# A change to a kernel

A Trainium2 kernel in raw Bass. Each change is traced through the code before it is run; then its result is given, and at the end why.

## The inputs

From the reference program:

~~~python
D_MODEL = 1024
BATCH = 1
SEQ = 512
DEPTH = 1
D_MIX = D_MODEL
MLA_HEADS = 4
MLA_NOPE = 128
MLA_ROPE = 64
MLA_QK = MLA_NOPE + MLA_ROPE
MLA_V = 128
MLA_Q_LORA = 384
MLA_KV_LORA = 256
DIFF_HEADS = 4
DIFF_DQK = 64
DIFF_DV = 2 * DIFF_DQK
IN_MLA = MLA_Q_LORA + MLA_KV_LORA + MLA_ROPE
IN_DIFF_Q = DIFF_HEADS * 2 * DIFF_DQK
IN_DIFF_V = DIFF_HEADS * DIFF_DV
IN_COLS = IN_MLA + 2 * IN_DIFF_Q + IN_DIFF_V
ROPE_THETA = 10000.0
Q_BLOCK = 128
RMS_EPS = 1e-6
PEER_HEADS = 8
PEER_NKEYS = 128
PEER_EXPERTS = PEER_NKEYS * PEER_NKEYS
PEER_DK_HALF = 128
PEER_TOPK = 16
PEER_CHUNK = 128
ADA_INIT = 0.2
DEPTH_2 = 2
N_A_LAYERS = DEPTH_2 // 2
N_B_LAYERS = DEPTH_2 - N_A_LAYERS
EPS = 1e-6
EXPAND = 2
CONV_D = EXPAND * D_MODEL
CONV_WIDTH = 3
N_HEADS = 16
HEAD_DIM = D_MODEL // N_HEADS
N_KV_GROUPS = 4
HEADS_PER_GROUP = N_HEADS // N_KV_GROUPS
ATTN_D = N_HEADS * HEAD_DIM
KV_D = N_KV_GROUPS * HEAD_DIM
N_BRANCH = 3
N_KV_STREAMS = 6
ROT_DIM = HEAD_DIM // 4
CMP_BLOCK = 32
def setup_inputs(seed=0):
    out = dict(first_inputs(seed))
    for name, value in second_inputs(seed + 1).items():
        if name != "x":
            out[name + "_2"] = value
    return out
def setup_inputs(seed=0):
    import zlib
    import numpy as np
    out = dict(_drawn_inputs(seed))
    spreads = {}
    factors = {'norm1_g': 8.0,
     'mla_q_lat_g': 8.0,
     'mla_w_q_up': 3.76,
     'mla_kv_lat_g': 8.0,
     'mla_q_g': 8.0,
     'mla_k_g': 8.0,
     'diff_q_g': 8.0,
     'diff_k_g': 8.0,
     'diff_lq1': 62.761,
     'diff_lk1': 6.235,
     'diff_lq2': 5.731,
     'diff_lk2': 2.947,
     'diff_subln_g': 8.0,
     'norm2_g': 8.0,
     'a_norm_2': 5.342,
     'kv_norm_2': 64.0,
     'cmp_pos_k_2': 58.207,
     'cmp_pos_v_2': 30.624,
     'b_norm_2': 64.0,
     'final_norm_2': 29.814}
    for name, (base, spread) in spreads.items():
        noise = np.random.default_rng([zlib.crc32(name.encode()), seed]).standard_normal(out[name].shape)
        drawn = base * np.exp(spread * noise) if base else spread * noise
        out[name] = __import__('jax').numpy.asarray(drawn.astype(out[name].dtype))
    for name, factor in factors.items():
        out[name] = (out[name] * factor).astype(out[name].dtype)
    return out
~~~

## The kernel

This version passes the check below. Parts that the changes do not touch are left out, as marked.

~~~python
from contextlib import ExitStack
import numpy as np
import concourse.bass as bass
from concourse import mybir
ALU = mybir.AluOpType
ACT = mybir.ActivationFunctionType
F32 = mybir.dt.float32
F32R = mybir.dt.float32r
U32 = mybir.dt.uint32
HI_BITS = 0xFFFFF000
AX_X = mybir.AxisListType.X
P = 128
S = 512
TB = S // P
D = 1024
DC = D // P
# ... lines 17 to 22 left out
PEER_H, NKEYS, TOPK = 8, 128, 16
HP = PEER_H * 2
HK = PEER_H * TOPK
CONV_D = 2048
CC = CONV_D // P
NSA_H, GROUPS, HD = 16, 4, 64
CMP_BLOCK, CMP_STRIDE, CMP_HID = 32, 16, 256
NCMP = S // CMP_STRIDE - 1
NCP = NCMP + 1
CMP_PAIRS = CMP_BLOCK // 2
SLC_BLOCK, N_SELECT, WINDOW = 64, 16, 512
assert S // SLC_BLOCK <= N_SELECT and WINDOW >= S
ARENA = 23040
# ... lines 36 to 43 stand in the diff
                  ("b_norm", 8), ("final", 8), ("q_lat", 3), ("kv_lat", 2), ("q_nope", 1), ("q_pe", 1),
                  ("k_nope", 1), ("k_pe", 1), ("dq", 1), ("dk", 1), ("subln", 1), ("conv", 48),
                  ("lam_q", 2), ("lam_k", 2)):
    COLS[_name] = (_at, _at + _n)
    _at += _n
NCOLS = _at
EPS_N = (D, Q_LORA, KV_LORA, P, 64)
CONSTS = {}
_at = 0
for _name, _n in (("ident", P), ("ones", P), ("ones64", P), ("rot64", P), ("rot16", P), ("iota", P),
                  ("mask", P), ("cos", S), ("sin", S),
                  ("cmp_add", TB * NCP), ("cmp_mul", TB * NCP), ("eps", len(EPS_N))):
# ... lines 56 to 58 left out
class Line:
    def __init__(self, sem, chained):
        self.sem, self.chained, self.count, self.steps, self.waited = sem, chained, 0, [], {}
    def wait(self, *marks):
        for sem, value in marks:
            if self.waited.get(sem.name, 0) < value:
                self.waited[sem.name] = value
                self.steps.append(lambda e, s=sem, v=value: e.wait_ge(s, v))
    def do(self, emit, *marks, alone=False):
        self.wait(*marks)
        if self.chained and self.count and not alone:
            self.wait((self.sem, self.count))
        self.count += 1
        self.steps.append(lambda e: emit(e).then_inc(self.sem, 1))
        return self.sem, self.count
    @property
    def last(self):
        return self.sem, self.count
    def run(self, engine):
        for step in self.steps:
            step(engine)
class Ring:
    def __init__(self, items):
        self.items, self.idle = items, [(k, ()) for k in range(len(items))]
    def take(self):
        assert self.idle, "no buffer is free"
        k, marks = self.idle.pop(0)
        return k, self.items[k], marks
    def free(self, k, *marks):
        self.idle.append((k, marks))
def skewed(tasks):
    active = []
    for task in tasks:
        active.insert(0, task)
        active = [x for x in active if next(x, "ended") != "ended"]
    while active:
        active = [x for x in active if next(x, "ended") != "ended"]
def build(nc, ins, out):
    ctx = ExitStack()
    with ctx:
        def sem(name):
# ... lines 100 to 106 stand in the diff
        act_r = sb("act_r", [P, 2, DC, S], F32R)
        weights_r = sb("weights_r", [P, AHEAD + 1, 2, SLOT], F32R)
        mask_mem = sb("mask_mem", [P, 2, S])
        whole_mem = sb("whole_mem", [P, 2, S])
        ring_mem = sb("ring_mem", [P, SLOTS, SLOT])
        mod = sb("mod", [P, 48])
        silu_c = sb("silu_c", [P, DC])
# ... lines 114 to 119 left out
        arena = sb("arena", [P, ARENA])
        arena_r = nc.alloc_sbuf_tensor_at("arena_r", [P, ARENA], F32R, offset=nc.lookup_mloc(arena).addr)
        banks_mem = ctx.enter_context(nc.psum_tensor("banks", [P, 8, 512], F32))
        def const(name):
            a, b = CONSTS[name]
            return consts[:, a:b]
# ... lines 126 to 128 left out
        pe = Line(sem("pe_done"), False)
        dve = Line(sem("dve_done"), True)
        act_e = Line(sem("act_done"), False)
        pool = Line(sem("pool_done"), True)
        sync = Line(sem("sync_unused"), False)
        slot_sems = [sem(f"slot{k}_loaded") for k in range(SLOTS)]
        slot_loads = [0] * SLOTS
        slots = Ring([ring_mem[:, k, :] for k in range(SLOTS)])
        banks = Ring([banks_mem[:, k, :] for k in range(8)])
        rstds = Ring([rstd_mem[:, k, :] for k in range(3)])
# ... lines 139 to 141 left out
        wholes = Ring([whole_mem[:, k, :] for k in range(2)])
        act_hl = [(act_r[:, 0, c, :], act_r[:, 1, c, :]) for c in range(DC)]
        squares = Ring([sq_mem[:, k, :] for k in range(2)])
        def load(dst, src, s, n, *marks):
            sync.wait(*marks)
            sync.steps.append(lambda e: e.dma_start(dst, src).then_inc(s, 16))
            return s, 16 * n
        def fetch(src):
            k, tile, freed = slots.take()
            n = src.shape[1]
            slot_loads[k] += 1
            return k, tile[:, 0:n], load(tile[:, 0:n], src, slot_sems[k], slot_loads[k], *freed)
        def fence(*lines):
            for line in lines or (pe, dve, act_e, pool, sync):
                line.wait(*[x.last for x in (pe, dve, act_e, pool) if x is not line and x.count])
        def eps_col(n):
            return const("eps")[:, EPS_N.index(n):EPS_N.index(n) + 1]
        def mm(out_, pairs, *marks, start=True, stop=True):
            def emit(e):
                for n, (a, b) in enumerate(pairs):
                    last = e.matmul(out_, a, b, start=start and n == 0, stop=stop and n == len(pairs) - 1)
                return last
            return pe.do(emit, *marks)
        def split(src, hi, lo, ready, freed=()):
            for at in range(0, src.shape[1], S):
                piece = slice(at, min(at + S, src.shape[1]))
                n = piece.stop - at
                tk, mask, mask_freed = masks.take()
                x, top, hi_, lo_ = src[:, piece], mask[:, 0:n], hi[:, piece], lo[:, piece]
                masked = dve.do(lambda e, x=x, top=top: e.tensor_single_scalar(
                    top.bitcast(U32), x.bitcast(U32), HI_BITS, ALU.bitwise_and), *ready, *mask_freed, alone=True)
                hi_done = act_e.do(lambda e, hi_=hi_, top=top: e.activation(hi_, top, ACT.Copy), masked, *freed)
                lo_done = dve.do(lambda e, lo_=lo_, x=x, top=top: e.tensor_tensor(lo_, x, top, ALU.subtract),
                                 masked, *freed, alone=True)
                masks.free(tk, hi_done, lo_done)
            return hi_done, lo_done
        def fetch_split(src, ring):
            k, raw, loaded = fetch(src)
            n = src.shape[1]
            rk, r, freed = ring.take()
            hi, lo = r[:, 0, 0:n], r[:, 1, 0:n]
# ... lines 183 to 191 stand in the diff
                prepared.append(fetch_split(plan.pop(0), splits))
        def next_split():
            prepare(AHEAD + 1)
            return prepared.pop(0)
        def three(w, x):
            return [(w[0], x[0]), (w[0], x[1]), (w[1], x[0])]
        def linear_whole(src, kc, acts, ready):
            k, w, loaded = fetch(src)
            b, bank, freed = banks.take()
            w = w.rearrange("p (c n) -> p c n", c=kc)
            done = mm(bank, [(w[:, c, :], acts[c]) for c in range(kc)], loaded, *freed, *ready)
            slots.free(k, done)
            return b, bank, done
        def linear(n_chunks, acts, ready):
            b, bank, freed = banks.take()
            for n in range(n_chunks):
                k, w, made = next_split()
                w = [x.rearrange("p (c n) -> p c n", c=DC) for x in w]
                for c in range(DC):
                    first, last = n + c == 0, (n, c) == (n_chunks - 1, DC - 1)
                    done = mm(bank, three([x[:, c, :] for x in w], acts[n * DC + c]), *made, *freed,
                              *ready[n * DC + c], start=first, stop=last)
                splits.free(k, done)
            return b, bank, done
        def linear_tokens(n_chunks, per, acts, ready):
            got = [banks.take() for _ in range(TB)]
            done = None
            for s_ in range(n_chunks):
                k, w, made = next_split()
                w = [x.rearrange("p (c n) -> p c n", c=per) for x in w]
                for tb in range(TB):
                    rows = slice(tb * P, (tb + 1) * P)
# ... lines 224 to 238 left out
        def rstd_of(b, bank, done, n):
            k, r, r_freed = rstds.take()
# ... lines 241 to 243 left out
            m2 = dve.do(lambda e: e.tensor_tensor(newton, r, r, ALU.mult), m, *n_freed)
# ... lines 245 to 247 left out
            made = dve.do(lambda e: e.tensor_tensor(r, r, newton, ALU.mult))
# ... lines 249 to 252 left out
        def apply_norm(gain, shift, k, r, made):
            marks = []
            for c in range(DC):
                wk, whole, w_freed = wholes.take()
# ... lines 257 to 260 left out
                both = split(whole, *act_hl[c], (m,))
# ... lines 262 to 275 left out
        def rope_stages(rings, parts, x, rot, cos, sin, ready, out_marks):
# ... lines 277 to 279 left out
            ck, tc, tc_freed = cos_ring.take()
            made = pool.do(lambda e: e.tensor_tensor(tc, x, cos, ALU.mult), ready, *tc_freed)
            yield
            sk, ts, ts_freed = sin_ring.take()
            m = dve.do(lambda e: e.tensor_tensor(ts, bank, sin, ALU.mult), turned, *ts_freed, alone=True)
            banks.free(b, m)
            for dst, rows in parts:
                m2 = dve.do(lambda e, dst=dst, rows=rows: e.tensor_tensor(dst, tc[rows, :], ts[rows, :], ALU.add),
                            made, m, alone=True)
# ... lines 289 to 291 left out
        s_x, s_cols, s_consts = sem("x_loaded"), sem("cols_loaded"), sem("consts_loaded")
# ... lines 293 to 296 left out
        at = 0
        for name, n, factor in (("norm1", 8, D ** 0.5), ("norm2", 8, D ** 0.5), ("a_norm", 8, D ** 0.5),
# ... lines 299 to 307 left out
            dve.do(lambda e, g=g, name=name, n=n, f=factor: e.tensor_scalar(g, col(name, 0, n), f, None, ALU.mult),
                   cols_in)
            at += n
        silu_done = act_e.do(lambda e: e.activation(silu_c[:, :], col("c", 0, 8), ACT.Silu), cols_in)
        def modulation(first, n):
            b, bank, freed = banks.take()
            for j in range(first, first + n):
                k, w, loaded = fetch(ins["ada_w"][j])
# ... lines 316 to 324 left out
        def modulated_gain(dst, scale_at):
            return dve.do(lambda e: e.scalar_tensor_tensor(dst, mod[:, scale_at:scale_at + 8], 1.0, dst,
                                                           ALU.add, ALU.mult))
        x_squares = squares_of([res[:, c, :] for c in range(DC)], const("ones"), (x_in, consts_in))
# ... lines 329 to 331 left out
        act_e.wait(gain_ready)
        dve.wait(gain_ready)
        h_ready = apply_norm(spans["norm1"], mod[:, 0:8], *x_rstd)
        pos = [0]
        def view(n, *dims):
            a = arena[:, pos[0]:pos[0] + n]
            pos[0] += n
# ... lines 339 to 346 stand in the diff
        k_nope = view(4 * S, 4, S)
        k_pe = view(2 * S, 2, S)
        v_mla = view(TB * S, TB, S)
        q_diff = view(4 * S, 4, S)
        k_diff = view(8 * S, 8, S)
        v_diff = view(TB * S, TB, S)
        head_end = pos[0]
        lat = view(3 * S, 3, S)
        normed_ring = Ring([view(S) for _ in range(4)])
        rope_rings = Ring([view(S) for _ in range(3)]), Ring([view(S) for _ in range(2)])
        halves = (slice(0, 64), slice(64, 128))
# ... lines 358 to 362 left out
        rope64 = (const("rot64"), const("cos"), const("sin"))
        def latent(n, gain):
            before = (pe.last, dve.last)
            for c in range(n):
                b, bank, done = linear(1, act_hl, h_ready)
                m = act_e.do(lambda e, c=c, bank=bank: e.activation(lat[:, c, :], bank, ACT.Copy), done, *before)
                banks.free(b, m)
            k, r, made = rstd_of(*squares_of([lat[:, c, :] for c in range(n)], const("ones"), (m,)), n * P)
# ... lines 371 to 374 left out
        def normed_head(make, dst, ones, n, gain):
            b, bank, done = make()
            yield
# ... lines 378 to 400 left out
        for tb in range(TB):
# ... lines 402 to 414 left out
        got, done = linear_tokens(4, 2, act_hl, h_ready)
        for tb, (b, bank) in enumerate(got):
            banks.free(b, act_e.do(lambda e, tb=tb, bank=bank: e.activation(v_diff[:, tb, :], bank, ACT.Copy), done))
        dve.do(lambda e: e.tensor_tensor(lam[:, 0:2], col("lam_q", 0, 2), col("lam_k", 0, 2), ALU.mult))
        b, bank, freed = banks.take()
        done = mm(bank[:, 0:2], [(const("ones"), lam[:, 0:2])], dve.last, *freed)
# ... lines 421 to 426 left out
        pos[0] = head_end
# ... lines 428 to 430 left out
        def exp_rows(score_pairs, qb):
            w = (qb + 1) * P
            b, bank, freed = banks.take()
            def emit(e):
                for n, (q, k) in enumerate(score_pairs):
                    e.matmul(bank[:, 0:w], q[:, qb * P:w], k[:, 0:w], start=n == 0, stop=False)
                return e.matmul(bank[:, w - P:w], const("ident"), const("mask"), start=False, stop=True)
            scored = pe.do(emit, *freed)
            sk, st, st_freed = stats.take()
# ... lines 440 to 442 left out
            exped = act_e.do(lambda e: e.activation(p[:, 0:w], bank[:, 0:w], ACT.Exp, bias=st[:, 0:1],
                                                    scale=1.0, accum_out=st[:, 1:2]), maxed, *p_freed)
            banks.free(b, exped)
            return pk, p[:, 0:w], sk, st, exped
        def transpose_rows(p, qb, dst, ready, freed, on):
            b, bank, b_freed = banks.take()
            def emit(e):
                for kb in range(qb + 1):
                    last = e.transpose(bank[:, kb * P:(kb + 1) * P], p[:, kb * P:(kb + 1) * P], const("ident"))
                return last
            turned = pe.do(emit, ready, *b_freed)
            src = bank[:, 0:(qb + 1) * P].rearrange("p (k q) -> p k q", q=P)
# ... lines 455 to 461 left out
        def values_mm(out_, v, turned, ready, first, last, *freed):
            def emit(e):
                for kb in range(TB):
                    x = e.matmul(out_[:, kb * P:S], v(kb), turned[:, kb, kb * P:S], start=first and kb == 0,
                                 stop=last and kb == TB - 1)
                return x
# ... lines 468 to 470 left out
        def attend(h, qb):
            hd = h % 4
            if h < MLA_H:
                pk, p, sk, st, exped = exp_rows(
# ... lines 475 to 479 left out
            else:
                pk, p, sk, st, exped = exp_rows([(q_diff[:, hd, :], k_diff[:, 2 * hd, :])], qb)
# ... lines 482 to 486 left out
                m2 = dve.do(lambda e: e.tensor_tensor(st2[:, 3:4], st2[:, 2:3], neg_lam, ALU.mult), b_, alone=True)
# ... lines 488 to 495 left out
            turned, copied = transpose_rows(p, qb, t, m, t_freed, act_e if qb % 2 else dve)
# ... lines 497 to 505 left out
            wk, whole, w_freed = wholes.take()
            if h < MLA_H:
                m = act_e.do(lambda e: e.activation(whole, bank, ACT.Copy), done, *w_freed)
            else:
                yield
                got_ = []
                yield from norm_stages(whole, bank, const("ones"), P, spans["subln"], done, w_freed, got_)
                m = got_[0]
            banks.free(b, m)
            both = split(whole, *act_hl[h], (m,))
            wholes.free(wk, both[1])
            mixed_marks[h] = both
        def modulate(first, n):
            modulation(first, n)
            yield
        tasks, at = [], 16
        for h in range(MLA_H + DIFF_H):
            tasks += [attend(h, qb) for qb in range(TB)]
            tasks.append(modulate(at, 4))
            at += 4
        assert at == 48
        skewed(tasks)
        mod_ready = dve.last
        def project_back(per, acts_, ready, gate):
            for n in range(DC):
                b, bank, done = linear(per, acts_, ready)
                g = gate[:, n:n + 1] if gate is not None else 1.0
                m = dve.do(lambda e, n=n, bank=bank, g=g: e.scalar_tensor_tensor(
                    res[:, n, :], bank, g, res[:, n, :], ALU.mult, ALU.add), done, alone=True)
                banks.free(b, m)
            return m
        x1 = project_back(1, act_hl, mixed_marks, mod[:, 16:24])
        modulated_gain(spans["norm2"], 32)
        fence(act_e, dve)
        dve.wait(dve.last)
        h2_ready = norm_model(spans["norm2"], mod[:, 24:32], (x1, mod_ready))
        fence()
        s_tables = sem("tables_loaded")
# ... lines 544 to 560 stand in the diff
        fpos = view(HK, PEER_H, TOPK).bitcast(U32)
        part_u = view(HK, PEER_H, TOPK).bitcast(U32)
        part = view(HK, PEER_H, TOPK)
# ... lines 564 to 585 stand in the diff
            p4 = picked.rearrange("p (h k b) -> p h k b", h=PEER_H, k=TOPK)
            flat = part.rearrange("p h k -> p (h k)").unsqueeze(2).broadcast_to([P, HK, TOPK])
            dve.do(lambda e: e.tensor_tensor(p3, flat, iota16.unsqueeze(1).broadcast_to([P, HK, TOPK]), ALU.is_equal))
            lists = topi.rearrange("p (h two) k -> p h two k", two=2)[:, :, half, :]
# ... lines 590 to 627 stand in the diff
            g3 = gij[:, 0, :].rearrange("p (h k) -> p h k", h=PEER_H)
            dve.do(lambda e: e.tensor_reduce(gsum, g3, AX_X, ALU.add), exped)
# ... lines 630 to 692 stand in the diff
            return [arena_r[:, base + k * 2 * width:base + (k + 1) * 2 * width].rearrange("p (s t) -> p s t", s=2)
# ... lines 694 to 709 stand in the diff
            for c in range(DC):
                b, bank, freed = banks.take()
                for i in range(i0, i0 + EG):
                    (_, coef, ready), (_, w, made) = coef_split[i], v_split[i]
                    done = mm(bank, three([x[:, c * P:(c + 1) * P] for x in w], coef), *ready, *made, *freed,
                              start=i == i0, stop=i == i0 + EG - 1)
# ... lines 716 to 744 stand in the diff
        fence()
        dve.wait(dve.last)
        h_ready = norm_model(spans["a_norm"], None, (dve.last,))
        conv_y = arena_r[:, 0:2 * CC * S].rearrange("p (s c t) -> p s c t", s=2, c=CC)
        conv_hl = [(conv_y[:, 0, c, :], conv_y[:, 1, c, :]) for c in range(CC)]
        conv_marks = []
        pos[0] = 2 * CC * S
        padded = Ring([view(S + 2) for _ in range(2)])
        work = Ring([view(S) for _ in range(8)])
        for k in range(2):
            pool.do(lambda e, k=k: e.memset(padded.items[k][:, 0:2], 0.0))
        dve.wait(pool.last)
        for n in range(CC):
            got = [linear(1, act_hl, h_ready) for _ in ("c", "u", "b", "z")]
            (bc, c_bank, c_done), (bu, u_bank, u_done), (bb, b_bank, b_done), (bz, z_bank, z_done) = got
            wc, c_sb, c_freed = work.take()
            m = act_e.do(lambda e, c_sb=c_sb, c_bank=c_bank: e.activation(c_sb, c_bank, ACT.Copy), c_done, *c_freed)
            banks.free(bc, m)
            vk, vp, v_freed = padded.take()
            m = dve.do(lambda e, vp=vp, c_sb=c_sb, u_bank=u_bank: e.tensor_tensor(vp[:, 2:S + 2], c_sb, u_bank,
                                                                                ALU.mult), m, u_done, *v_freed)
# ... lines 766 to 770 left out
            wt, acc, a_freed = work.take()
            dve.do(lambda e, acc=acc, vp=vp, n=n: e.tensor_scalar(acc, vp[:, 0:S], col("conv", n), None, ALU.mult),
                   *a_freed)
            for k in (1, 2):
                m = dve.do(lambda e, acc=acc, vp=vp, n=n, k=k: e.scalar_tensor_tensor(
                    acc, vp[:, k:k + S], col("conv", k * CC + n), acc, ALU.mult, ALU.add))
# ... lines 777 to 781 left out
            both = split(acc, *conv_hl[n], (m,))
# ... lines 783 to 786 left out
        dve.wait(x3)
        kv_ready = norm_model(spans["kv_norm"], None, (x3,))
        pos[0] = 0
# ... lines 790 to 804 left out
        s_pos, s_w2 = sem("pos_loaded"), sem("w2_loaded")
# ... lines 806 to 815 left out
        for which in range(2):
            for g in range(GROUPS):
# ... lines 818 to 821 left out
                m2 = dve.do(lambda e, t=t, g=g, bank=bank: e.tensor_copy(t[64:128, g, 0:S - 1], bank[64:128, 1:S]),
# ... lines 823 to 825 left out
        pool.wait(tables_in)
        dve.wait(tables_in)
# ... lines 828 to 838 left out
        skewed([rotated_keys(which, m_, dst) for which, dst in enumerate((k_slc, k_win)) for m_ in range(2)])
        got, done = linear_tokens(4, 2, act_hl, kv_ready)
        for tb, (b, bank) in enumerate(got):
            banks.free(b, act_e.do(lambda e, tb=tb, bank=bank: e.activation(v_sw[:, tb, :], bank, ACT.Copy), done))
        for which in range(2):
# ... lines 844 to 846 left out
            for hc in range(2):
                b, bank, freed = banks.take()
                b2, bank2, freed2 = banks.take()
                def emit(e, which=which, hc=hc, bank=bank, bank2=bank2, w1v=w1v):
                    for l in range(CMP_PAIRS):
                        e.matmul(bank[:, 0:1], w1v[l // 4][:, l % 4, hc * P:(hc + 1) * P],
                                 pe_cols[:, which * 16 + l:which * 16 + l + 1], start=l == 0, stop=l == CMP_PAIRS - 1)
                    for l in range(CMP_PAIRS):
                        a = 2 * l
                        last = e.matmul(bank2[:, 0:P].rearrange("p (g n) -> p g n", g=GROUPS),
                                        w1v[l // 4][:, l % 4, hc * P:(hc + 1) * P],
                                        strm[which][:, :, a:a + CMP_STRIDE * (NCP - 1) + 1:CMP_STRIDE],
                                        start=l == 0, stop=l == CMP_PAIRS - 1)
                    return last
# ... lines 861 to 870 left out
        b, bank, freed = banks.take()
        done = mm(bank[:, 0:P], [(w2[:, hc, 0:P], hidden[:, hc, :]) for hc in range(2)], m, w2_in, *freed)
# ... lines 873 to 881 left out
        b, bank, freed = banks.take()
        def emit(e, bank=bank):
            for g in range(GROUPS):
                for hc in range(2):
                    last = e.matmul(bank[:, g * HD:(g + 1) * HD], hidden_v[:, hc * GROUPS + g, :], w2[:, hc, P:P + HD], start=hc == 0,
                                    stop=hc == 1)
            return last
        done = pe.do(emit, m4, *freed)
        for g in range(GROUPS):
            for i in range(GROUPS):
                rows = slice(i * NCP, (i + 1) * NCP)
# ... lines 893 to 897 left out
        pos[0] = after_kv
# ... lines 899 to 909 left out
        for tb in range(TB):
            rows = slice(tb * P, (tb + 1) * P)
# ... lines 912 to 924 left out
        for qb in range(TB):
            b, bank, freed = banks.take()
            def emit(e, qb=qb, bank=bank):
                for c in range(DC):
                    for j in range(2):
                        g = 2 * (c // 4) + j
                        n = g * 4 + c % 4
                        last = e.matmul(bank[:, n * NCP:(n + 1) * NCP], q_raw[:, c, qb * P:(qb + 1) * P],
                                        kcmp[:, g, :], start=True, stop=True)
                return last
            done = pe.do(emit, q_ready, dve.last, *freed)
            s3 = bank.rearrange("p (h n) -> p h n", n=NCP)
            wide = [P, NSA_H, NCP]
# ... lines 938 to 953 left out
            def emit(e, bank=bank):
                for g in range(GROUPS):
                    last = e.transpose(bank[:, g * P:(g + 1) * P],
                                       cmp_p[:, 4 * g:4 * g + 4, :].rearrange("p h n -> p (h n)"), const("ident"))
                return last
# ... lines 959 to 966 left out
        skewed([rotated_queries(c) for c in range(DC)])
# ... lines 968 to 972 left out
        def nsa_attend(c, j, qb, branch):
# ... lines 974 to 976 left out
            pk, p, sk, st, exped = exp_rows([(q_rot[:, c, :], keys_[:, g, :])], qb)
            yield
            gate = gates4[:, qb, g * 4 + i, branch + 1:branch + 2]
# ... lines 980 to 987 left out
            turned, copied = transpose_rows(p, qb, t[branch], m, t_freed, act_e if branch else dve)
# ... lines 989 to 996 left out
            marks = [nsa[q, br] for q in range(TB) for br in range(2)]
# ... lines 998 to 1014 left out
        skewed([nsa_attend(c, j, qb, branch) for c in range(DC) for j in range(2) for qb in range(TB)
                for branch in range(2)])
# ... lines 1017 to 1020 left out
        pos[0] = 0
        result = view(DC * S, DC, S)
        k, r, made = rstd_of(*squares_of([res[:, c, :] for c in range(DC)], const("ones"), (x4,)), D)
        s_out = sem("out_stored")
# ... lines 1025 to 1027 left out
        sync.wait(stored)
        with nc.Block() as block:
            @block.sync
            def _(e):
                sync.run(e)
            @block.tensor
            def _(e):
                pe.run(e)
            @block.vector
            def _(e):
                dve.run(e)
            @block.scalar
            def _(e):
                act_e.run(e)
            @block.gpsimd
            def _(e):
# ... lines 1044 to 1051 left out
def make_consts():
# ... lines 1053 to 1062 left out
    pos = np.arange(S, dtype=np.float32)
# ... lines 1064 to 1087 left out
def lay_out(a):
# ... lines 1089 to 1111 left out
    for name, one, two in (("lam_q", "diff_lq1", "diff_lq2"), ("lam_k", "diff_lk1", "diff_lk2")):
# ... lines 1113 to 1119 left out
    w_in = np.concatenate([w[:, o0:o1], kpe, kpe, w[:, :o0], w[:, o2:o4]], axis=1)
# ... lines 1121 to 1134 left out
    pos = [g[n].reshape(CMP_PAIRS, P).T for n in ("cmp_pos_k_2", "cmp_pos_v_2")]
    w2k, w2v = (g[n].reshape(2, P, HD).transpose(1, 0, 2) for n in ("cmp_w2_k_2", "cmp_w2_v_2"))
    a_w_in = chunked(g["a_w_in_2"][0]).reshape(4, CC, P, -1)[[1, 2, 0, 3]].transpose(1, 0, 2, 3).reshape(4 * CC, P, -1)
    w_out = chunked(g["a_w_out_2"][0]).reshape(DC, P, 2, -1).transpose(0, 2, 1, 3).reshape(2 * DC, P, -1)
# ... lines 1139 to 1167 left out
def kernel(**inputs):
# ... lines 1169 to 1172 left out
    ins = {k[3:]: nc.dram_tensor(k, list(v.shape), F32, kind="ExternalInput").ap() for k, v in arrays.items()}
# ... lines 1174 to 1177 left out
~~~

## The check

Each version is built for the chip and then run in the instruction-level simulator with its race detector on. The run must end, and the outputs must be finite and agree with the reference within bounds. A version can fail by a data race, a semaphore race, a deadlock, NaN or inf, wrong values, a read of memory that it has not written, or a refusal by the build. The simulator fills memory that was never written with NaN and refuses most reads of bytes that still belong to an earlier tile. The race detector takes semaphore waits and drains, with what follows from them, as order. Queue order serves between TensorE's matmuls and transposes, except in the row-tile case below; on another engine it does not order a compute instruction's write after an earlier compute instruction's read, whatever the distance. It also counts as data races, when nothing orders them, two engines on one PSUM bank and 32-partition quadrant, reads included; two matmuls from different row tiles of one tiling mode into one bank and quadrant; and two Pool instructions in which different Q7 cores both read or both write the same 16 partitions, the cores being counted from each operand's start partition. A wait on an engine's compute instruction covers its earlier compute instructions. Most reads of SBUF or PSUM bytes last written under another tensor's name are refused, padding included.

## Change 1, to the kernel above

~~~diff
--- before.py
+++ after.py
@@ -36,8 +36,10 @@
 SLOT = 1024
 SLOTS = 4
 AHEAD = 2
-GT = 64
+GT = 32
 EG = 4
+STASHED = [i for i in range(96) if i % 2]
+STASH_EVERY = 5
 COLS = {}
 _at = 0
 for _name, _n in (("c", 8), ("ada_b", 48), ("norm1", 8), ("norm2", 8), ("a_norm", 8), ("kv_norm", 8),
@@ -100,7 +102,8 @@
             return ctx.enter_context(nc.semaphore(name))
         def sb(name, shape, dt=F32):
             return ctx.enter_context(nc.sbuf_tensor(name, shape, dt))
-        gates_dram = nc.dram_tensor("gates_scratch", [NKEYS, P, S], F32, kind="Internal").ap()
+        gates_dram = nc.dram_tensor("gates_scratch", [S // GT, P, NKEYS * GT], F32, kind="Internal").ap()
+        gelus_dram = nc.dram_tensor("gelus_scratch", [len(STASHED), P, S], F32, kind="Internal").ap()
         consts = sb("consts", [P, NCONSTS])
         cols = sb("cols", [P, NCOLS])
         res = sb("res", [P, DC, S])
@@ -183,9 +186,11 @@
             made = split(raw, hi, lo, (loaded,), freed)
             slots.free(k, made[1])
             return rk, (hi, lo), made
-        plan = [ins[name][i] for name in ("w_in", "w_dv", "w_out", "peer_q", "peer_u", "a_w_in", "a_w_out",
-                                          "w_kvc", "w_kvs", "w_vsw", "w_gates", "b_q", "b_z", "b_w_out")
-                for i in range(ins[name].shape[0])]
+        plan = [ins[name][i] for name in ("w_in", "w_dv", "w_out", "peer_q") for i in range(ins[name].shape[0])]
+        plan += [ins["peer_u"][i] for i in STASHED]
+        plan += [ins["peer_u"][i] for i in range(NKEYS) if i not in STASHED]
+        plan += [ins[name][i] for name in ("a_w_in", "a_w_out", "w_kvc", "w_kvs", "w_vsw", "w_gates", "b_q", "b_z",
+                                           "b_w_out") for i in range(ins[name].shape[0])]
         prepared = []
         def prepare(n):
             while len(prepared) < n and plan:
@@ -339,8 +344,9 @@
             assert pos[0] <= ARENA, pos[0]
             if len(dims) == 2:
                 return a.rearrange("p (a b) -> p a b", a=dims[0])
-            if len(dims) == 3:
-                return a.rearrange("p (a b c) -> p a b c", a=dims[0], b=dims[1])
+            if len(dims) >= 3:
+                names = "abcd"[:len(dims)]
+                return a.rearrange(f"p ({' '.join(names)}) -> p {' '.join(names)}", **dict(zip(names, dims)))
             return a
         q_nope = view(4 * S, 4, S)
         q_pe = view(2 * S, 2, S)
@@ -544,17 +550,9 @@
         a = CONSTS["cos"][0]
         tables_in = load(consts[:, a:a + 2 * S], ins["tables2"], s_tables, 1)
         pos[0] = 0
-        peer_q = view(HP * S, HP, S)
-        g_t = view(S)
-        i_t = view(S)
-        j_t = view(S)
-        after_q = pos[0]
-        keys = view(HP * P, HP, P)
-        top_s = view(HP * P, HP, P)
-        replaced = view(P)
-        sums_b = view(256)
-        topv = view(HP * TOPK, HP, TOPK)
-        topi_u = view(HP * TOPK, HP, TOPK).bitcast(U32)
+        g_t, i_t, j_t = (view(S) for _ in range(3))
+        topv = view(TB * HP * TOPK, TB * HP, TOPK)
+        topi_u = view(TB * HP * TOPK, TB * HP, TOPK).bitcast(U32)
         topi = view(HP * TOPK, HP, TOPK)
         cand = view(PEER_H * 256, PEER_H, 256)
         fv = view(HK, PEER_H, TOPK)
@@ -564,22 +562,73 @@
         picked = view(HK * TOPK)
         gij = view(3 * HK, 3, HK)
         gsum = view(PEER_H)
+        hot_j = Ring([view(4 * P, 4, P) for _ in range(3)])
+        hot_raw = Ring([view(4 * P, 4, P) for _ in range(2)])
+        hot_i = Ring([view(4 * P, 4, P) for _ in range(3)])
+        stash_ring = Ring([view(S) for _ in range(3)])
+        stage_at = pos[0]
+        stages = Ring([view(GT * P, P, GT) for _ in range(2)])
+        pos[0] = stage_at
+        keys = view(HP * P, HP, P)
+        query_ring = Ring([view(S) for _ in range(2)])
+        score_ring = Ring([view(S) for _ in range(3)])
+        def top16(rows, ready):
+            steps = (lambda e, v, i, x: e.max(v[:, 0:8], x),
+                     lambda e, v, i, x: e.max_index(i[:, 0:8], v[:, 0:8], x),
+                     lambda e, v, i, x: e.match_replace(x, v[:, 0:8], x, -3e38),
+                     lambda e, v, i, x: e.max(v[:, 8:16], x),
+                     lambda e, v, i, x: e.max_index(i[:, 8:16], v[:, 8:16], x))
+            marks = [ready] * len(rows)
+            for step in steps:
+                marks = [dve.do(lambda e, row=row, step=step: step(e, *row), mark, alone=True)
+                         for row, mark in zip(rows, marks)]
+            return marks[-1]
         s_keys = sem("keys_loaded")
         keys_in = load(keys.rearrange("p a b -> p (a b)"), ins["keys"], s_keys, 1)
-        for hp in range(HP):
-            b, bank, done = linear(1, act_hl, h2_ready)
-            if hp % 2:
-                m = dve.do(lambda e, hp=hp, bank=bank: e.tensor_copy(peer_q[:, hp, :], bank), done, alone=True)
-            else:
-                m = act_e.do(lambda e, hp=hp, bank=bank: e.activation(peer_q[:, hp, :], bank, ACT.Copy), done)
-            banks.free(b, m)
-        q_marks = (dve.last, act_e.last)
-        def top16(vals, idx, src, scratch):
-            dve.do(lambda e: e.max(vals[:, 0:8], src))
-            dve.do(lambda e: e.max_index(idx[:, 0:8], vals[:, 0:8], src))
-            dve.do(lambda e: e.match_replace(scratch, vals[:, 0:8], src, -3e38))
-            dve.do(lambda e: e.max(vals[:, 8:16], scratch))
-            return dve.do(lambda e: e.max_index(idx[:, 8:16], vals[:, 8:16], scratch))
+        def best_keys(hp):
+            b, q_bank, done = linear(1, act_hl, h2_ready)
+            qk, q, q_freed = query_ring.take()
+            copied = act_e.do(lambda e: e.activation(q, q_bank, ACT.Copy), done, *q_freed)
+            banks.free(b, copied)
+            yield
+            b, bank, freed = banks.take()
+            def emit(e):
+                for tb in range(TB):
+                    rows = slice(tb * P, (tb + 1) * P)
+                    last = e.matmul(bank[:, rows], q[:, rows], keys[:, hp, :], start=True, stop=True)
+                return last
+            done = pe.do(emit, copied, keys_in, *freed)
+            query_ring.free(qk, done)
+            sk, scores, s_freed = score_ring.take()
+            copied = act_e.do(lambda e: e.activation(scores, bank, ACT.Copy), done, *s_freed)
+            banks.free(b, copied)
+            yield
+            m = top16([(topv[:, tb * HP + hp, :], topi_u[:, tb * HP + hp, :], scores[:, tb * P:(tb + 1) * P])
+                       for tb in range(TB)], copied)
+            score_ring.free(sk, m)
+        skewed([best_keys(hp) for hp in range(HP)])
+        stash_sems = [sem(f"stash{k}_stored") for k in range(3)]
+        stash_stores = [0] * 3
+        stash_todo, stash_at, unfinished = list(STASHED), {}, []
+        def store(dst, src, s, n):
+            act_e.wait(act_e.last)
+            act_e.steps.append(lambda e: e.dma_start(dst, src).then_inc(s, 16))
+            return s, 16 * n
+        def finish_stash():
+            if unfinished:
+                i, b, bank, done = unfinished.pop()
+                k, a, freed = stash_ring.take()
+                m = act_e.do(lambda e: e.activation(a, bank, ACT.Gelu), done, *freed)
+                banks.free(b, m)
+                stash_stores[k] += 1
+                stash_at[i] = store(gelus_dram[STASHED.index(i)], a, stash_sems[k], stash_stores[k])
+                stash_ring.free(k, stash_at[i])
+        def stash_next():
+            if stash_todo:
+                i = stash_todo.pop(0)
+                new = (i, *linear(1, act_hl, h2_ready))
+                finish_stash()
+                unfinished.append(new)
         iota16 = const("iota")[:, 0:TOPK]
         def pick(dst, half):
             p3 = picked.rearrange("p (a b) -> p a b", b=TOPK)
@@ -590,38 +639,28 @@
             dve.do(lambda e: e.tensor_tensor(p4, p4, lists.unsqueeze(2).broadcast_to([P, PEER_H, TOPK, TOPK]),
                                              ALU.mult))
             return dve.do(lambda e: e.tensor_reduce(dst, p3, AX_X, ALU.add))
-        for tb in range(TB):
-            for quad in range(HP // 4):
-                b, bank, freed = banks.take()
-                def emit(e, quad=quad, bank=bank, tb=tb):
-                    for j in range(4):
-                        hp = 4 * quad + j
-                        last = e.matmul(bank[:, j * P:(j + 1) * P], peer_q[:, hp, tb * P:(tb + 1) * P],
-                                        keys[:, hp, :], start=True, stop=True)
-                    return last
-                done = pe.do(emit, *q_marks, keys_in, *freed)
-                m = act_e.do(lambda e, quad=quad, bank=bank: e.activation(
-                    top_s[:, 4 * quad:4 * quad + 4, :], bank.rearrange("p (a b) -> p a b", a=4), ACT.Copy),
-                    done, dve.last)
-                banks.free(b, m)
-            dve.wait(m)
-            for hp in range(HP):
-                top16(topv[:, hp, :], topi_u[:, hp, :], top_s[:, hp, :], replaced)
-            dve.do(lambda e: e.tensor_copy(topi, topi_u))
-            v4 = topv.rearrange("p (h two) k -> p h two k", two=2)
-            dve.do(lambda e: e.tensor_tensor(
+        turned_before = []
+        def best_sums(tb):
+            of_block = slice(tb * HP, (tb + 1) * HP)
+            dve.do(lambda e: e.tensor_copy(topi, topi_u[:, of_block, :]))
+            v4 = topv[:, of_block, :].rearrange("p (h two) k -> p h two k", two=2)
+            summed = dve.do(lambda e: e.tensor_tensor(
                 cand.rearrange("p h (a b) -> p h a b", a=TOPK),
                 v4[:, :, 0, :].unsqueeze(3).broadcast_to([P, PEER_H, TOPK, TOPK]),
                 v4[:, :, 1, :].unsqueeze(2).broadcast_to([P, PEER_H, TOPK, TOPK]), ALU.add))
-            for h in range(PEER_H):
-                top16(fv[:, h, :], fpos[:, h, :], cand[:, h, :], sums_b)
+            stash_next()
+            for h0 in range(0, PEER_H, 4):
+                top16([(fv[:, h, :], fpos[:, h, :], cand[:, h, :]) for h in range(h0, h0 + 4)], summed)
+                stash_next()
+        def gates_and_keys(tb):
             dve.do(lambda e: e.tensor_tensor(gij[:, 0, :].rearrange("p (h k) -> p h k", h=PEER_H), fv,
                                              fv[:, :, 0:1].broadcast_to([P, PEER_H, TOPK]), ALU.subtract),
-                   pe.last)
+                   *turned_before)
             exped = act_e.do(lambda e: e.activation(gij[:, 0, :], gij[:, 0, :], ACT.Exp), dve.last)
             dve.do(lambda e: e.tensor_single_scalar(part_u, fpos, 4, ALU.logical_shift_right))
             dve.do(lambda e: e.tensor_copy(part, part_u))
             pick(gij[:, 1, :], 0)
+            stash_next()
             dve.do(lambda e: e.tensor_single_scalar(part_u, fpos, 15, ALU.bitwise_and))
             dve.do(lambda e: e.tensor_copy(part, part_u))
             pick(gij[:, 2, :], 1)
@@ -630,63 +669,86 @@
             dve.do(lambda e: e.reciprocal(gsum, gsum))
             m = dve.do(lambda e: e.tensor_tensor(g3, g3, gsum.unsqueeze(2).broadcast_to([P, PEER_H, TOPK]), ALU.mult))
             b, bank, freed = banks.take()
-            def emit(e, bank=bank):
+            def emit(e):
                 for j in range(3):
                     last = e.transpose(bank[:, j * P:(j + 1) * P], gij[:, j, :], const("ident"))
                 return last
             done = pe.do(emit, m, *freed)
+            turned_before[:] = [done]
             for j, dst in enumerate((g_t, i_t, j_t)):
-                m = dve.do(lambda e, j=j, dst=dst, bank=bank, tb=tb: e.tensor_copy(
-                    dst[:, tb * P:(tb + 1) * P], bank[:, j * P:(j + 1) * P]), done)
+                m = act_e.do(lambda e, j=j, dst=dst: e.activation(dst[:, tb * P:(tb + 1) * P],
+                                                                  bank[:, j * P:(j + 1) * P], ACT.Copy), done)
             banks.free(b, m)
-        fence()
-        pos[0] = after_q
-        stage_a = peer_q.rearrange("p a b -> p (a b)").rearrange("p (i t) -> p i t", t=GT)
-        stage_b = view(GT * P, P, GT)
-        stages = Ring([stage_a, stage_b])
-        hot_i = Ring([view(4 * P, 4, P) for _ in range(3)])
-        hot_j = Ring([view(4 * P, 4, P) for _ in range(3)])
-        dve.wait(dve.last)
+            stash_next()
+            return m
         s_gates = [sem("gates_stored_a"), sem("gates_stored_b")]
         stores = [0, 0]
-        for t0 in range(0, S, GT):
-            gk, stage, stage_freed = stages.take()
-            for q0 in range(t0, t0 + GT, 4):
-                ik, hi, i_freed = hot_i.take()
-                jk, hj, j_freed = hot_j.take()
-                dve.wait(*i_freed, *j_freed)
+        staging = {}
+        def dense_gates(q0, ready):
+            wide = [P, 4, P]
+            lanes = const("iota").unsqueeze(1).broadcast_to(wide)
+            jk, hj, j_freed = hot_j.take()
+            rk, raw, r_freed = hot_raw.take()
+            ik, hi, i_freed = hot_i.take()
+            m = dve.do(lambda e: e.tensor_tensor(raw, lanes, i_t[:, q0:q0 + 4].unsqueeze(2).broadcast_to(wide),
+                                                 ALU.is_equal), ready, *r_freed, alone=True)
+            hj_made = dve.do(lambda e: e.tensor_tensor(hj, lanes, j_t[:, q0:q0 + 4].unsqueeze(2).broadcast_to(wide),
+                                                       ALU.is_equal), *j_freed, alone=True)
+            for j in range(4):
+                hi_made = act_e.do(lambda e, j=j: e.activation(hi[:, j, :], raw[:, j, :], ACT.Copy,
+                                                               scale=g_t[:, q0 + j:q0 + j + 1]), m, *i_freed)
+            hot_raw.free(rk, hi_made)
+            yield
+            b, bank, freed = banks.take()
+            def emit(e):
                 for j in range(4):
-                    t = q0 + j
-                    m = dve.do(lambda e, hi=hi, j=j, t=t: e.tensor_scalar(
-                        hi[:, j, :], const("iota"), i_t[:, t:t + 1], g_t[:, t:t + 1], ALU.is_equal, ALU.mult),
-                        alone=True)
-                for j in range(4):
-                    t = q0 + j
-                    m2 = dve.do(lambda e, hj=hj, j=j, t=t: e.tensor_scalar(
-                        hj[:, j, :], const("iota"), j_t[:, t:t + 1], None, ALU.is_equal), alone=True)
-                b, bank, freed = banks.take()
-                def emit(e, bank=bank, hi=hi, hj=hj):
-                    for j in range(4):
-                        last = e.matmul(bank[:, j * P:(j + 1) * P], hj[:, j, :], hi[:, j, :], start=True, stop=True)
-                    return last
-                done = pe.do(emit, m, m2, *freed)
-                hot_i.free(ik, done)
-                hot_j.free(jk, done)
-                src = bank.rearrange("p (t i) -> p i t", i=P)
-                m = act_e.do(lambda e, stage=stage, src=src, a=q0 - t0: e.activation(
-                    stage[:, :, a:a + 4], src, ACT.Copy), done, *stage_freed)
-                banks.free(b, m)
-            stores[gk] += 1
-            stages.free(gk, load(gates_dram[:, :, t0:t0 + GT].rearrange("i j t -> j i t"), stage, s_gates[gk],
-                                 stores[gk], m))
+                    last = e.matmul(bank[:, j * P:(j + 1) * P], hj[:, j, :], hi[:, j, :], start=True, stop=True)
+                return last
+            done = pe.do(emit, hj_made, hi_made, *freed)
+            hot_i.free(ik, done)
+            hot_j.free(jk, done)
+            yield
+            at = q0 % GT
+            if at == 0:
+                staging["k"] = stages.take()
+            gk, stage, stage_freed = staging["k"]
+            src = bank.rearrange("p (t i) -> p i t", i=P)
+            m = act_e.do(lambda e: e.activation(stage[:, :, at:at + 4], src, ACT.Copy), done, *stage_freed)
+            banks.free(b, m)
+            if at == GT - 4:
+                stores[gk] += 1
+                stages.free(gk, store(gates_dram[q0 // GT], stage.rearrange("p i t -> p (i t)"), s_gates[gk], stores[gk]))
+        def stash_task():
+            stash_next()
+            yield
+        best_sums(0)
+        for tb in range(TB):
+            ready = gates_and_keys(tb)
+            if tb + 1 < TB:
+                best_sums(tb + 1)
+            if tb == 0:
+                act_e.wait(pe.last, dve.last)
+            tasks = []
+            for n, q0 in enumerate(range(tb * P, (tb + 1) * P, 4)):
+                tasks.append(dense_gates(q0, ready))
+                if n % STASH_EVERY == STASH_EVERY - 1:
+                    tasks.append(stash_task())
+            skewed(tasks)
+        while stash_todo:
+            stash_next()
+        finish_stash()
         gates_ready = [(s_gates[k], 16 * stores[k]) for k in range(2)]
+        stash_ready = [(stash_sems[k], 16 * stash_stores[k]) for k in range(3)]
         fence()
         for line in (sync, act_e, dve):
-            line.wait(*gates_ready)
+            line.wait(*gates_ready, *stash_ready)
         pos[0] = 0
-        gate_tiles = [view(S) for _ in range(4)]
-        gelus = Ring([view(S)])
-        coef_whole = Ring([view(S)])
+        gates = Ring([view(EG * S, S // GT, EG, GT) for _ in range(2)])
+        gate_sems = [sem(f"gates{k}_loaded") for k in range(2)]
+        gate_loads = [0] * 2
+        stashes = squares
+        back_sems = [sem(f"stash{k}_loaded") for k in range(2)]
+        back_loads = [0] * 2
         def views_r(n, width):
             base = pos[0]
             view(n * 2 * width)
@@ -694,16 +756,48 @@
                     for k in range(n)]
         coefs = Ring(views_r(EG + 2, S))
         down_w = Ring(views_r(EG + 2, SLOT))
-        gate_sems = [sem(f"gate{k}_loaded") for k in range(4)]
-        gate_loads = [0] * 4
-        gates = Ring(gate_tiles)
-        def expert_gates(i):
-            k, tile, freed = gates.take()
-            gate_loads[k] += 1
-            return k, tile, load(tile, gates_dram[i], gate_sems[k], gate_loads[k], *freed)
-        def split_down():
+        gate_tiles, coef_split, v_split, stash_tiles = [], [], [], {}
+        def fetch_gates():
+            i = len(gate_tiles) * EG
+            if i < NKEYS:
+                k, tile, freed = gates.take()
+                gate_loads[k] += 1
+                src = gates_dram[:, :, i * GT:(i + EG) * GT].rearrange("b j it -> j b it")
+                gate_tiles.append((k, tile, load(tile.rearrange("p b i t -> p b (i t)"), src, gate_sems[k],
+                                                 gate_loads[k], *freed)))
+        stash_order = sorted(STASHED)
+        def fetch_stash():
+            if stash_order:
+                i = stash_order.pop(0)
+                k, tile, freed = stashes.take()
+                back_loads[k] += 1
+                stash_tiles[i] = (k, tile, load(tile, gelus_dram[STASHED.index(i)], back_sems[k], back_loads[k],
+                                                *freed))
+        def coefficients(i):
+            gk, gate, gate_in = gate_tiles[i // EG]
+            if i in STASHED:
+                ring, (ak, a, gelu) = stashes, stash_tiles[i]
+            else:
+                b, bank, done = linear(1, act_hl, h2_ready)
+                for _ in range(2):
+                    split_down(i + 3)
+                ring, (ak, a, a_freed) = wholes, wholes.take()
+                gelu = act_e.do(lambda e: e.activation(a, bank, ACT.Gelu), done, *a_freed)
+                banks.free(b, gelu)
+            a3 = a.rearrange("p (b t) -> p b t", t=GT)
+            m = dve.do(lambda e: e.tensor_tensor(a3, a3, gate[:, :, i % EG, :], ALU.mult), gelu, gate_in, alone=True)
+            if i % EG == EG - 1:
+                gates.free(gk, m)
+                fetch_gates()
+            ck, coef, c_freed = coefs.take()
+            both = split(a, coef[:, 0, :], coef[:, 1, :], (m,), c_freed)
+            ring.free(ak, both[1])
+            if i in STASHED:
+                fetch_stash()
+            coef_split.append((ck, (coef[:, 0, :], coef[:, 1, :]), both))
+        def split_down(end):
             i = len(v_split)
-            if i < NKEYS:
+            if i < min(end, NKEYS) and down_w.idle:
                 v_split.append(fetch_split(ins["peer_v"][i], down_w))
         def down(i0):
             prepare(AHEAD + 1)
@@ -716,29 +810,21 @@
                 m = dve.do(lambda e, c=c, bank=bank: e.scalar_tensor_tensor(
                     res[:, c, :], bank, mod[:, 40 + c:41 + c], res[:, c, :], ALU.mult, ALU.add), done, alone=True)
                 banks.free(b, m)
+                if c == 1 and i0 + EG + 1 in STASHED:
+                    coefficients(i0 + EG + 1)
                 if c == 3:
-                    split_down()
+                    split_down(NKEYS)
             for i in range(i0, i0 + EG):
                 coefs.free(coef_split[i][0], done)
                 down_w.free(v_split[i][0], done)
-        coef_split, v_split = [], []
+        for _ in range(2):
+            fetch_gates()
+        for _ in range(2):
+            fetch_stash()
         for i in range(NKEYS):
-            gk, gate, gate_in = expert_gates(i)
-            b, bank, done = linear(1, act_hl, h2_ready)
-            if len(v_split) <= i:
-                split_down()
-            ak, a, a_freed = gelus.take()
-            gelu = act_e.do(lambda e, a=a, bank=bank: e.activation(a, bank, ACT.Gelu), done, *a_freed)
-            banks.free(b, gelu)
-            hk, whole, h_freed = coef_whole.take()
-            m = dve.do(lambda e, whole=whole, a=a, gate=gate: e.tensor_tensor(whole, a, gate, ALU.mult),
-                       gelu, gate_in, *h_freed, alone=True)
-            gelus.free(ak, m)
-            gates.free(gk, m)
-            ck, coef, c_freed = coefs.take()
-            both = split(whole, coef[:, 0, :], coef[:, 1, :], (m,), c_freed)
-            coef_whole.free(hk, both[1])
-            coef_split.append((ck, (coef[:, 0, :], coef[:, 1, :]), both))
+            if len(coef_split) <= i:
+                coefficients(i)
+            split_down(i + 1)
             if i >= EG and i % EG == 0:
                 down(i - EG)
         down(NKEYS - EG)
~~~

### Trace

1. The hunks in order.
 - Constants: GT becomes 32, STASHED is the 48 odd indices below 96, STASH_EVERY is 5.
 - DRAM scratch: `gates_dram` is [16, 128, 4096], `gelus_dram` is [48, 128, 512].
 - `plan`: `peer_u` is fetched odd ones first.
 - `view` accepts four dims.
 - Arena: a new layout, with `keys`, `query_ring` and `score_ring` laid over `stages`.
 - Top-k: `top16` is interleaved, with in-place `match_replace`; `best_keys` is a generator.
 - Stash: `store` issues DMAs on the ACT queue; `stash_next` and `finish_stash` use three semaphores.
 - Gates: `best_sums`, `gates_and_keys` and `dense_gates`.
 - Expert phase: gates load four experts at a time, stashed gelus come back into `squares`, and `coefficients`, `split_down(end)` and `down` change.

2. Does the arena fit? 3·512 + 1024 + 1024 + 256 + 2048 + 4·128 + 2048 + 384 + 8 = 8840 words. `hot_j` 1536, `hot_raw` 1024, `hot_i` 1536 and `stash_ring` 1536 bring `stage_at` to 14472. The stages add 2·4096, giving 22664 words, or 90656 bytes, against 23040 words, or 92160 bytes. Later lines of the small block (around 561) are printed. The overlay takes 2048+1024+1536 = 4608, inside 8192. Expert phase: 2·2048 + 6·2·512 + 6·2·1024 = 22528 words. Both fit.

3. Does the plan order match its consumers? `best_keys` takes 16 `peer_q` tiles. `stash_todo` then runs 1, 3, ..., 95, and `while stash_todo` drains it. `coefficients` calls `linear` for 0, 2, ..., 94, 96, ..., 127, the order of the third part of the plan.

4. `best_keys` under `skewed`, newest task first. `query_ring` is taken in stage 1 and freed in stage 2: two held, two items. `score_ring` holds two of three. The query copy waits for the earlier PE mark, and the score copy waits for the last top16 mark. Each generator binds `q_bank`, `bank`, `q` and `scores` once, so the deferred lambdas see the right tiles.

5. `top16` uses `alone=True`. Is read-after-write on VectorE covered? Each row's step passes the mark of that row's previous step, so `match_replace(x, ..., x)` waits for `max_index`, and the second `max` waits for it. The DRAIN alone would not do, as the Trainium skill says under "VectorE: DVE Perf Modes"; here a semaphore stands in every link. The operand is overwritten over exactly its own address range, and a 128- or 256-wide row is not needed afterwards. `topv` first writes are `alone`; earlier arena work by VectorE was closed by `dve.wait(dve.last)` before `norm_model`.

6. `best_sums(tb+1)` overwrites `topi`, `cand`, `fv` and `fpos`. It is emitted after `gates_and_keys(tb)` has read `topi`, `fv` and `fpos`, and its first instructions are chained. `gij` is also read by the transposes; `*turned_before` waits for that PE mark. `exped` waits for the subtraction, and `tensor_reduce` waits for `exped`.

7. `dense_gates`: `hi` is built by ScalarE with `scale=g_t[...]`, and `g_t` was also written by ScalarE. Is that same-engine read ordered? The raw compare waits for `ready`, the last of the three copies, and the activation waits for `m`. Order follows transitively, and on later tasks the VectorE line has already passed that value. A per-partition scale operand is legal.
 `raw` reuse waits for `hi_made`; `hj` and `hi` reuse waits for PE `done`. The `hot_j` and `hot_i` rings hold at most two of three.

8. Stages overlay `keys` and the score tiles. `act_e.wait(pe.last, dve.last)` at `tb == 0` is emitted before any stage write. Only ScalarE writes stages. The earlier ScalarE writes of `q` and `scores` are followed by PE and VectorE readers included in that wait, so the overlay is clean.

9. Stores. Eight tasks fill one stage (at = 0, 4, ..., 28), then `store` waits for `act_e.last`, which is the last copy. Each stage is stored 8 times, so each semaphore ends at 128. The stash has 48 stores over three semaphores, 256 each. A new stash write waits for the previous store's full count, so no two DMAs share a semaphore in flight. The skill's page "DMA: Bandwidth & Descriptors" requires the full 16 per transfer; every mark is 16·n.

10. Phase border. `fence()` plus `line.wait(*gates_ready, *stash_ready)` covers sync, ScalarE and VectorE. Might VectorE's own earlier arena accesses race with its new `lo` writes? The last `raw` and `hj` compares are waited for by ScalarE and PE, whose last marks the fence makes VectorE wait for; the older work is chained ahead of the transposes, which wait for its last mark. Ordered.

11. Layout. `gates_dram[b][j][i*32+t]` is stored from a stage [j, i, t]. The load of columns i·32 to (i+4)·32 gives [128, 16, 128] onto tile [128, 16, 4, 32]. `a3` is [128, 16, 32] and `gate[:, :, i % EG, :]` is [128, 16, 32], with token = 32b+t. Values agree.

12. Gate tiles: groups 0 and 1 load first; at i=3 the mark `m` frees one and group 2 is fetched. `m` covers the earlier VectorE reads. The last `fetch_gates` calls find i = 128 and do nothing.

13. Stashes in `squares`: 1 and 3 load first, then 5 after 1's `both[1]`. The in-place multiply waits for the load, the split waits for `m`, and `both[1]` is the last reader of `a`; `hi` reads the mask instead. The dtype of `sq_mem` is declared in a left-out line. The loads wait for the marks freed by `squares_of`, and sync has passed the fence.

14. `coefs`: at i=4 five are held, and `down(0)` at c=1 adds 5, making six of six; then four are freed. At i=96, 97 is not stashed. Appends stay in index order.
 `down_w`: i=0 gives 2 splits, i=2 gives 4, i=4 gives 6; `down(0)` at c=3 finds none idle and skips. At i=96 98 splits exist; at 97, 98, 99 they become 100, 101, 102, so `down(96)` has all four. `down(124)` likewise has 124 to 127.

15. Deadlock? Every wait names an instruction already emitted on its line, and DMAs follow the same rule, so no cycle forms. Banks: a stash holds one or two and the dense tasks one or two, out of eight.

16. With three or more dims `view` passes every size to `rearrange`, including the last; the product equals the width, so the pattern is consistent.

17. Weighing. No fault follows from the printed lines. The riskiest new access is the first stage write over `keys` and the scores, closed by `act_e.wait(pe.last, dve.last)`. Next is ScalarE's read of `g_t`, closed through `ready` and `m`. Residual risk lies in the in-place `match_replace` and in left-out lines. The forecast is a pass.

Verdict before the run: it passes the check (chance of passing: 85 in 100).

### Result

The version passed the check.

## Why change 1 passed

A near version was refused by the build:

~~~text
AssertionError: ran out of SBUF while allocating tensor arena (dt.float32[128, 24064]); need 96256B, have 92192B (base=137152, top=229344)
  line 1261, in kernel: build(nc, ins, out)
  line 123, in build: arena = sb("arena", [P, ARENA])
  line 104, in sb: return ctx.enter_context(nc.sbuf_tensor(name, shape, dt))
~~~

From that version to this one:

~~~diff
--- before.py
+++ after.py
@@ -33,5 +33,5 @@
 SLC_BLOCK, N_SELECT, WINDOW = 64, 16, 512
 assert S // SLC_BLOCK <= N_SELECT and WINDOW >= S
-ARENA = 24064
+ARENA = 23040
 SLOT = 1024
 SLOTS = 4
@@ -587,7 +587,7 @@
         keys_in = load(keys.rearrange("p a b -> p (a b)"), ins["keys"], s_keys, 1)
         def best_keys(hp):
-            b, bank, done = linear(1, act_hl, h2_ready)
+            b, q_bank, done = linear(1, act_hl, h2_ready)
             qk, q, q_freed = query_ring.take()
-            copied = act_e.do(lambda e: e.activation(q, bank, ACT.Copy), done, *q_freed)
+            copied = act_e.do(lambda e: e.activation(q, q_bank, ACT.Copy), done, *q_freed)
             banks.free(b, copied)
             yield
@@ -747,5 +747,5 @@
         gate_sems = [sem(f"gates{k}_loaded") for k in range(2)]
         gate_loads = [0] * 2
-        stashes = Ring([view(S) for _ in range(2)])
+        stashes = squares
         back_sems = [sem(f"stash{k}_loaded") for k in range(2)]
         back_loads = [0] * 2
~~~

The version holds because the arena stayed at `ARENA = 23040` words, 92160 bytes, while the expert phase gained larger gate tiles. The near version's refusal shows the limit: its arena of 24064 words needed 96256 bytes, and only 92192 remained above base 137152. That limit comes from the build message. The present arena leaves 32 bytes.

The line that makes the smaller arena sufficient is `stashes = squares`. In the expert phase the two gate tiles take 2·2048 words, `coefs` 6·2·512 and `down_w` 6·2·1024, together 22528. The near version's `Ring([view(S) for _ in range(2)])` adds 1024 words and reaches 23552, which `assert pos[0] <= ARENA` would reject at 23040 (that mix was not run).

Borrowing `squares` is safe in order. `fence()` and the waits on `*stash_ready` precede the loads, each reload waits for `*freed`, and `ring.free(ak, both[1])` names the last reader.

The gate phase also fits, because `pos[0] = stage_at` lays `keys` and the query and score tiles over `stages`, peaking at 22664 words. `act_e.wait(pe.last, dve.last)` orders the first stage write after the old readers. No run removed that wait.

The diff from the near version also renames the first `bank` in `best_keys` to `q_bank`. The deferred lambda of the query copy would otherwise read the `bank` bound later for the scores, so by the code this rename is needed for right values as well. The near version stopped at the arena allocation, so no run shows the effect of the old name.

The trace in hindsight. The forecast was right. Step 2 decided the case: 22664 words in the gate phase and 22528 in the expert phase both recount correctly against 23040. Step 4 rightly checks that `q_bank` and `bank` are each bound once, which the near version did not satisfy. Step 13 closes the reuse of `squares` by `both[1]`, though it rested on the left-out dtype of `sq_mem`. The recount of step 14 also agrees: six `coefs` during `down(0)`, and 98, 100, 101 and 102 splits at i = 96 to 99. The pass settles the doubts left about in-place `match_replace` and the left-out lines only for this check, not for a chip.

To carry over. When a change enlarges tiles inside a hand-carved arena, add up each phase's views against the arena, and the arena in bytes against the SBUF left. Where a ring is borrowed to save space, confirm that its earlier users are fenced and that each reload waits for the last reader.
